# A change to a kernel

A Trainium2 kernel in raw Bass. Each change is traced through the code before it is run; then its result is given, and at the end why.

## The inputs

From the reference program:

~~~python
D_MODEL = 1024
BATCH = 1
SEQ = 1024
DEPTH = 1
DEC_BATCH = 8
DEC_SEQ = 4
PAST_LEN = 512
PAGE_SIZE = 128
NSA_HEADS = 8
NSA_KV_HEADS = 2
NSA_GROUP = NSA_HEADS // NSA_KV_HEADS
NSA_HEAD_DIM = 64
NSA_WIDTH = NSA_HEADS * NSA_HEAD_DIM
NSA_KV_WIDTH = NSA_KV_HEADS * NSA_HEAD_DIM
CMP_BLOCK = 32
CMP_STRIDE = 16
CMP_HIDDEN = 2 * NSA_HEAD_DIM
SEL_BLOCK = 64
SEL_TOPN = 16
WINDOW = 512
GLA_HEADS = 4
GLA_KEY_WIDTH = D_MODEL // 2
GLA_VAL_WIDTH = D_MODEL
GLA_DK = GLA_KEY_WIDTH // GLA_HEADS
GLA_DV = GLA_VAL_WIDTH // GLA_HEADS
GLA_GATE_RANK = 16
GLA_GATE_TAU = 16.0
GLA_CHUNK = 32
Q_BLOCK = 128
NORM_EPS = 1e-6
NEG_INF = -1e30
TINY = 1e-30
FORCE_BONUS = 1e4
IN_SIZES = (NSA_WIDTH, 6 * NSA_KV_WIDTH, 3 * NSA_HEADS, NSA_WIDTH, GLA_KEY_WIDTH, GLA_KEY_WIDTH, GLA_VAL_WIDTH, GLA_GATE_RANK, GLA_VAL_WIDTH, 2 * D_MODEL)
D_IN = NSA_WIDTH * 2 + 6 * NSA_KV_WIDTH + 3 * NSA_HEADS + 2 * GLA_KEY_WIDTH + 2 * GLA_VAL_WIDTH + GLA_GATE_RANK + 2 * D_MODEL
~~~

The reference program's inputs, by name, type and shape:

~~~text
x_prompt: float32 [1, 1024, 1024]
x_sample: float32 [8, 4, 1024]
cache_k_cmp: float32 [1, 40, 128, 2, 64]
cache_v_cmp: float32 [1, 40, 128, 2, 64]
cache_k_slc: float32 [1, 40, 128, 2, 64]
cache_v_slc: float32 [1, 40, 128, 2, 64]
cache_k_win: float32 [1, 8, 512, 2, 64]
cache_v_win: float32 [1, 8, 512, 2, 64]
state_gla: float32 [1, 8, 4, 128, 256]
page_table: int32 [8, 4]
norm_g: float32 [1, 1024]
w_in: float32 [1, 1024, 6952]
phi_k_pe: float32 [1, 32, 64]
phi_k_w1: float32 [1, 2048, 128]
phi_k_w2: float32 [1, 128, 64]
phi_v_pe: float32 [1, 32, 64]
phi_v_w1: float32 [1, 2048, 128]
phi_v_w2: float32 [1, 128, 64]
gla_alpha_up: float32 [1, 16, 512]
gla_alpha_b: float32 [1, 512]
gla_norm_g: float32 [1, 256]
w_branch_a: float32 [1, 512, 1024]
w_branch_b: float32 [1, 1024, 1024]
w_out: float32 [1, 1024, 1024]
final_norm_g: float32 [1024]
~~~

## The kernel

This version passes the check below. Parts that the changes do not touch are left out, as marked.

~~~python
from contextlib import ExitStack
import concourse.bass as bass
from concourse import mybir
F32 = mybir.dt.float32
FR = mybir.dt.float32r
I32 = mybir.dt.int32
ALU = mybir.AluOpType
ACT = mybir.ActivationFunctionType
AX = mybir.AxisListType.X
P = 128
D = 1024
KT = D // P
SEQ = 1024
# ... lines 14 to 16 left out
TILES = PT + 1
# ... lines 18 to 20 left out
H, G, R, HD = 8, 2, 4, 64
CB, CS = 32, 16
NCP = (SEQ - CB) // CS + 1
NCS = (PAST + DS - CB) // CS + 1
WIN = 512
GH, DK, DV = 4, 128, 256
# ... lines 27 to 36 left out
def hybrid_step(nc, a, outs):
# ... lines 38 to 47 left out
    def sem(name):
        if name not in sem_names:
            sem_names[name] = spare.pop() if spare else ctx.enter_context(
                nc.semaphore(name if stage == 0 else f"{name}_{stage}"))
        return sem_names[name]
# ... lines 53 to 59 left out
    def at(name, shape, offset, dt=F32):
        return nc.alloc_sbuf_tensor_at(name, shape, dt, offset=SB0 + offset)
    def linker(eng, name):
        s = sem(name)
        def link(ins):
            link_count[name] = link_count.get(name, 0) + 1
            ins.then_inc(s, 1)
            eng.wait_ge(s, link_count[name])
        return link
    with ctx:
        ps = ctx.enter_context(nc.psum_tensor("ps", [P, 8, 512], F32))
        ident = at("ident", [P, P], 0)
        tri = at("tri", [P, P], 512)
        small = at("small", [P, 256], 1024)
        gate = at("gate", [P, TILES, 24], 2048)
# ... lines 75 to 78 left out
        hH_all = at("hH", [P, 3, KT, NF], HH, FR)
        hL_all = at("hL", [P, 3, KT, NF], HH + 33792, FR)
        hH, hL = (tuple(x[:, n, :, :] for n in range(3)) for x in (hH_all, hL_all))
        RING = HH + 67584
# ... lines 83 to 85 left out
        REST = RING + 28672
# ... lines 87 to 95 left out
        rstd = small[:, 32:41]
# ... lines 97 to 106 left out
        NB = 4
# ... lines 108 to 138 left out
        FIRST = len(tiles)
# ... lines 140 to 145 left out
        tiles += [Tile("mb", f, w_cols(w_in, C_MRG + D + P * f)) for f in range(KT)]
# ... lines 147 to 159 left out
        class Ring:
            def __init__(self, tiles, raw, wH, wL, nraw, whole, of=""):
                self.tiles, self.raw, self.wH, self.wL, self.nraw, self.whole, self.of = tiles, raw, wH, wL, nraw, whole, of
            def load(self, eng, c):
                if c >= self.nraw:
                    eng.wait_ge(sem(f"{self.of}w_low"), c - self.nraw + 1)
                self.start(eng, c)
            def start(self, eng, c):
                t = self.tiles[c]
                view = self.raw[:, c % self.nraw, 0:t.kt * t.m].rearrange("p (k c) -> p k c", c=t.m)
                for rows, col, n, src in t.parts:
                    eng.dma_start(view[rows, :, col:col + n], src).then_inc(sem(f"{self.of}w_loaded{c % self.nraw}"), 16)
            def loaded(self, eng, c):
                eng.wait_ge(sem(f"{self.of}w_loaded{c % self.nraw}"),
                            16 * sum(len(t.parts) for t in self.tiles[c % self.nraw:c + 1:self.nraw]))
            def high(self, act, c):
                self.loaded(act, c)
                if c >= 2:
                    self.tile_done(act, c - 2)
                    act.wait_ge(sem(f"{self.of}w_low"), c - 1)
                n = self.tiles[c].kt * self.tiles[c].m
                nc.scalar.activation(self.wH[:, c % 2, 0:n], self.raw[:, c % self.nraw, 0:n], ACT.Copy)\
                    .then_inc(sem(f"{self.of}w_high"), 1)
            def low(self, dve, c):
                dve.wait_ge(sem(f"{self.of}w_high"), c + 1)
                if c >= 2:
                    self.tile_done(dve, c - 2)
                n = self.tiles[c].kt * self.tiles[c].m
                nc.vector.tensor_tensor(self.wL[:, c % 2, 0:n], self.raw[:, c % self.nraw, 0:n],
                                        self.wH[:, c % 2, 0:n].bitcast(F32), ALU.subtract).then_inc(sem(f"{self.of}w_low"), 1)
            def tile_done(self, eng, c):
                if c < self.whole:
                    eng.wait_ge(sem(f"{self.of}f_done"), c + 1)
                else:
                    eng.wait_ge(sem("u_done"), sum(len(t.thirds) for t in self.tiles[self.whole:c + 1]))
            def products(self, c, n, bank, xH, xL, k0=0, k1=KT):
                t = self.tiles[c]
                for k in range(k0, min(k1, t.kt)):
                    for i, (w, x) in enumerate(((self.wH, xH), (self.wH, xL), (self.wL, xH))):
                        mm = nc.tensor.matmul(ps[0:t.m, bank, 0:NF], w[:, c % 2, t.m * k:t.m * k + t.m],
                                              x[n][:, k, :], start=(k == 0 and i == 0),
                                              stop=(k == t.kt - 1 and i == 2))
                return mm
        ring = Ring(tiles, raw, wH, wL, 2, FIRST)
        qT = at("qT", [P, R, TOK], REST)
        kT = at("kT", [P, 2, TOK], REST + 16896)
        vtok = at("vtok", [P, TILES, 256], REST + 25344)
        kcT = at("kcT", [P, 2, TOK], REST + 34560)
        vT = at("vT", [P, 2, TOK], REST + 43008)
        x_all = at("x_all", [P, TILES, D], REST + 51456)
# ... lines 210 to 217 stand in the diff
        vc = at("vc", [P, P], REST + 83648)
        kcs = at("kcs", [P, DB, NCS], REST + 84160)
        vcs = at("vcs", [NCS, DB, P], REST + 85152)
        def fm_tile(j):
            return (kcT[:, 0, :], kcT[:, 1, :], kT[:, 0, :], kT[:, 1, :], vT[:, 0, :], vT[:, 1, :])[j]
        def gather_cmp(pool, n):
            if n >= NPG:
                pool.wait_ge(sem("pT_done"), n - NPG + 1)
            src = a[("cache_k_cmp", "cache_v_cmp")[n // DB]].rearrange("o n (s j) g d -> (o n s) (j g d)", j=4)
            pool.indirect_dma_start(pages[:, n % NPG, :], None, src,
                                    bass.IndirectOffsetOnAxis(ap=idx[:, n % DB:n % DB + 1], axis=0))\
                .then_inc(sem(f"page_loaded{n % NPG}"), 16)
        w1 = at("w1", [P, 16, P], REST + 43008)
        w1L = at("w1L", [P, 16, P], REST + 43008, FR)
        w1H = [at("w1Ha", [P, 8, P], RING + 8192, FR), at("w1Hb", [P, 8, P], REST + 96288, FR)]
        bsumw = at("bsumw", [P, P], REST + 79040)
        ones = small[:, 56:57]
        def load_w1(eng, kv):
            eng.dma_start(w1[:, :, :], a[("phi_k_w1", "phi_v_w1")[kv]][0].rearrange("(s p) c -> p s c", p=P))\
                .then_inc(sem("w1_loaded"), 16)
        def w1_high(act, kv):
            act.wait_ge(sem("w1_loaded"), 16 * (kv + 1))
            for j in range(2):
                nc.scalar.activation(w1H[j][:, :, :], w1[:, 8 * j:8 * j + 8, :], ACT.Copy).then_inc(sem("w1_high"), 1)
        def bias_rows(dve, link, kv):
            dve.wait_ge(sem("w1_loaded"), 16 * (kv + 1))
            if kv == 1:
                dve.wait_ge(sem("hid_done"), 1)
            for s in range(16):
                col = pe2[:, kv, s:s + 1]
                if s == 0:
                    ins = nc.vector.tensor_scalar(bsumw[:, :], w1[:, s, :], col, None, ALU.mult)
                else:
                    ins = nc.vector.scalar_tensor_tensor(out=bsumw[:, :], in0=w1[:, s, :], scalar=col, in1=bsumw[:, :],
                                                         op0=ALU.mult, op1=ALU.add)
                link(ins)
            dve.sem_inc(sem("bias_rows"), 1)
        def w1_low(dve, kv):
            for j in range(2):
                dve.wait_ge(sem("w1_high"), 2 * kv + j + 1)
                nc.vector.tensor_tensor(w1L[:, 8 * j:8 * j + 8, :], w1[:, 8 * j:8 * j + 8, :],
                                        w1H[j][:, :, :].bitcast(F32), ALU.subtract).then_inc(sem("w1_low"), 1)
        NU = 3 * NP
        NE = NU - NLATE
        unit = {"pe": 0, "act": 0, "dve": 0, "sp": 0}
        def unit_of(u):
            c, n = todo[u]
            return c, n, tiles[c], 3 - u % 2 if u < NE else 2
        def gated_before(u):
# ... lines 267 to 270 left out
            else:
                eng.wait_ge(sem("f_act"), u + 1)
        def slot_stored(eng, u):
            if u >= NSTG:
                eng.wait_ge(sem(f"p_stored{u % NSTG}"), 16 * (u // NSTG))
        def units(name, count):
            first = unit[name]
            unit[name] = min(NU, first + count)
            return range(first, unit[name])
        def pe_units(pe, count=1):
            for u in units("pe", count):
                c, n, t, bank = unit_of(u)
                if n == t.thirds[0]:
                    pe.wait_ge(sem("w_low"), c + 1)
                if u >= 2:
                    unit_out(pe, u - 2)
                if u >= NE:
                    unit_out(pe, u - 1)
                ring.products(c, n, bank, hH, hL).then_inc(sem("u_done"), 1)
        def act_units(act, count=1):
            for u in units("act", count):
                c, n, t, bank = unit_of(u)
                act.wait_ge(sem("u_done"), u + 1)
                slot_stored(act, u)
                func = ACT.Sigmoid if t.kind in ("za", "zb", "ma", "mb") else ACT.Copy
                nc.scalar.activation(stg[:, u % NSTG, :], ps[:, bank, 0:NF], func,
                                     scale=DK ** -0.5 if t.kind == "gq" else 1.0).then_inc(sem("f_act"), 1)
                if n == t.thirds[-1] and c + 2 < NT:
                    ring.high(act, c + 2)
        def dve_units(dve, count=1):
            for u in units("dve", count):
                c, n, t, bank = unit_of(u)
                if t.kind in ("za", "zb"):
                    dve.wait_ge(sem("f_act"), u + 1)
                    z, x = stg[:, u % NSTG, :], ps[:, bank, 0:NF]
                    if t.kind == "za":
                        ins = nc.vector.tensor_tensor(z, x, z, ALU.mult)
                    else:
                        ins = nc.vector.scalar_tensor_tensor(out=z, in0=x, scalar=gn_col[:, t.i % 2:t.i % 2 + 1], in1=z,
                                                             op0=ALU.mult, op1=ALU.mult)
                    ins.then_inc(sem("f_dve"), 1)
                if n == t.thirds[-1] and c + 2 < NT:
                    ring.low(dve, c + 2)
        def sp_units(sp, count=1):
            for u in units("sp", count):
                c, n, t, bank = unit_of(u)
                if n == t.thirds[0] and c + 3 < NT:
                    ring.load(sp, c + 3)
                unit_out(sp, u)
# ... lines 320 to 327 stand in the diff
        block = joined.enter_context(nc.Block())
        @block.tensor
        def _(pe):
# ... lines 331 to 341 stand in the diff
                if c >= 1:
                    pe.wait_ge(sem("w_low"), c + 1)
                if c >= 2:
                    pe.wait_ge(sem("t_act"), c - 1)
                for n in range(3):
                    mm = ring.products(c, n, 3 * (c % 2) + n, hH, hL)
                    if n < 2:
                        for t in keys_turned(c)[n:n + 1]:
                            turn_keys(t)
# ... lines 351 to 356 stand in the diff
                pe.wait_ge(sem("h_low"), 3)
                ring.products(0, 0, 0, hH, hL, 0, half)
                turn_x(3)
                turn_x(4)
                ring.products(0, 0, 0, hH, hL, half, KT)
                turn_x(5)
                pe.wait_ge(sem("w_low"), 2)
                ring.products(1, 0, 3, hH, hL, 0, half)
                turn_x(6)
# ... lines 366 to 371 stand in the diff
                pe.wait_ge(sem("h_low"), TILES)
                ring.products(1, 1, 4, hH, hL)
                ring.products(0, 2, 2, hH, hL).then_inc(sem("f_done"), 1)
                ring.products(1, 2, 5, hH, hL).then_inc(sem("f_done"), 1)
            def turn_keys(t):
                n = rows_of(t)
                if t == 0:
                    pe.wait_ge(sem("t_act"), NKEY)
                if t >= 1:
                    pe.wait_ge(sem("ktok_copied"), t)
                    pe.wait_ge(sem("v_copied"), t)
                for j in range(6):
                    mm = nc.tensor.transpose(ps[0:n, 6 + j // 4, P * (j % 4):P * (j % 4) + P],
                                             fm_tile(j)[:, P * t:P * t + n], ident[:, :])
                mm.then_inc(sem("tok_done"), 1)
            def turn_gates():
                for t in range(TILES):
                    n = rows_of(t)
                    mm = nc.tensor.transpose(ps[0:n, 7, 24 * t:24 * t + 24], gaT[0:24, P * t:P * t + n],
                                             ident[0:24, 0:24])
                mm.then_inc(sem("gate_done"), 1)
            pe.wait_ge(sem("consts"), 3)
            first_tiles()
            for c in range(2, FIRST):
                tile(c)
            pe.wait_ge(sem("t_act"), FIRST - 1)
            pe_units(pe)
            pe.wait_ge(sem("t_act"), FIRST)
            turn_gates()
            pe.wait_ge(sem("ga_low"), 1)
            pe_units(pe, 8)
        @block.gpsimd
        def _(pool):
            pool.memset(ssq, 1.0).then_inc(sem("consts"), 1)
            for m in (ident, tri):
                pool.memset(m[:, :], 0.0 if m is ident else 1.0).then_inc(sem("consts0"), 1)
            pool.wait_ge(sem("consts0"), 2)
            pool.affine_select(out=ident[:, :], in_=ident[:, :], compare_op=ALU.not_equal, fill=1.0,
                               base=0, pattern=[[-1, P]], channel_multiplier=1).then_inc(sem("consts"), 1)
            pool.affine_select(out=tri[:, :], in_=tri[:, :], compare_op=ALU.is_ge, fill=0.0,
                               base=0, pattern=[[1, P]], channel_multiplier=-1).then_inc(sem("consts"), 1)
            pool.dma_start(ab_col, a["gla_alpha_b"].rearrange("o (k p) -> p (o k)", p=P),
                           allow_slow_non_contiguous=True).then_inc(sem("vectors"), 16)
            pool.dma_start(gn_col, a["gla_norm_g"].rearrange("o (k p) -> p (o k)", p=P),
                           allow_slow_non_contiguous=True).then_inc(sem("vectors"), 16)
            for v, name in enumerate(("phi_k_pe", "phi_v_pe")):
                for par in range(2):
                    pool.dma_start(pe2[HD * par:HD * par + HD, v, :],
                                   a[name][0].rearrange("(s q) d -> q d s", q=2)[par],
                                   allow_slow_non_contiguous=True).then_inc(sem("vectors"), 16)
            pool.dma_start(pt_all, a["page_table"].rearrange("b g -> (b g)").unsqueeze(0)
                           .to_broadcast([P, DB * NPAGES])).then_inc(sem("table"), 16)
            for r in range(R):
                for g in range(G):
                    pool.memset(slope[:, G * r + g:G * r + g + 1], slope_of(r, g)).then_inc(sem("slopes"), 1)
            pool.wait_ge(sem("slopes"), H)
            for g in range(G):
                for r in range(R):
                    pool.memset(qs_col[HD * g:HD * g + HD, r:r + 1], -HD ** -0.5 / slope_of(r, g))\
                        .then_inc(sem("qscales"), 1)
                pool.wait_ge(sem("qscales"), R * (g + 1))
            for q in range(4):
                pool.iota(pbase[32 * q:32 * q + 32, :], pattern=[[0, 1]], base=0,
                          channel_multiplier=1).then_inc(sem("pbase"), 1)
                pool.wait_ge(sem("pbase"), q + 1)
            pool.memset(gS[64:128, :].bitcast(F32), 0.0).then_inc(sem("gS_zero"), 1)
            pool.wait_ge(sem("gS_zero"), 1)
            pool.wait_ge(sem("idx_ready"), 1)
            for n in range(NPG):
                gather_cmp(pool, n)
        @block.vector
        def _(dve):
            link = linker(dve, "dve_link")
            def variance(i):
                t0, t1 = norm_groups[i]
                dve.wait_ge(sem("squares"), t1)
                link(nc.vector.tensor_scalar(rstd[:, t0:t1], ssq[:, t0:t1], 1.0 / D, EPS, ALU.mult, ALU.add))
                dve.sem_inc(sem("var_ready"), 1)
            def normed(i):
                t0, t1 = norm_groups[i]
# ... lines 452 to 480 stand in the diff
            ring.low(dve, 1)
            low_of_h(3)
            variance(4)
            normed(4)
            low_of_h(4)
            variance(5)
            normed(5)
            low_of_h(5)
            low_of_h(6)
            low_of_h(7)
            low_of_h(8)
            dve.wait_ge(sem("table"), 16)
            dve.wait_ge(sem("pbase"), 4)
            for q in range(NPAGES):
                rr = slice(32 * q, 32 * q + 32)
                link(nc.vector.tensor_scalar(
                    idx[rr, :], pt_all[rr, :].rearrange("p (b g) -> p b g", g=NPAGES)[:, :, q],
                    32, None, ALU.mult))
                link(nc.vector.tensor_tensor(idx[rr, :], idx[rr, :], pbase[rr, :].to_broadcast([32, DB]), ALU.add))
            dve.sem_inc(sem("idx_ready"), 1)
            for c in range(FIRST):
                for t in keys_turned(c):
                    n = rows_of(t)
                    dve.wait_ge(sem("tok_done"), t + 1)
                    nc.vector.tensor_copy(ktok[0:n, t, :], ps[0:n, 6, :]).then_inc(sem("ktok_copied"), 1)
                ring.low(dve, c + 2)
            dve.wait_ge(sem("gS_zero"), 1)
            dve.wait_ge(sem("t_act"), FIRST)
            b = 3 * ((FIRST - 1) % 2)
            nc.vector.tensor_tensor(split3(gS[96:112, :]), ps[64:80, b:b + 3, 0:NF],
                                    split3(gS[64:80, :].bitcast(F32)), ALU.subtract).then_inc(sem("ga_low"), 1)
            dve.wait_ge(sem("vectors"), 16 * 6)
            link(nc.vector.memset(ones, 1.0))
            dve_units(dve, 5)
            bias_rows(dve, link, 0)
            w1_low(dve, 0)
            dve_units(dve, 4)
        @block.scalar
        def _(act):
            def squares(i):
                for t in range(*norm_groups[i]):
                    n = rows_of(t)
                    act.wait_ge(sem(f"x_loaded{t}"), 16)
                    if t >= 1:
                        act.wait_ge(sem("squares"), t)
                    nc.scalar.activation(junk1[0:n, 0:D], x_all[0:n, t, :], ACT.Square,
                                         accum_out=ssq[0:n, t:t + 1]).then_inc(sem("squares"), 1)
            def root(i):
                t0, t1 = norm_groups[i]
                act.wait_ge(sem("var_ready"), i + 1)
# ... lines 531 to 543 stand in the diff
            squares(0)
# ... lines 545 to 555 stand in the diff
            ring.high(act, 1)
            high_of_h(3)
            squares(4)
            root(4)
            high_of_h(4)
            squares(5)
            root(5)
            high_of_h(5)
            high_of_h(6)
            high_of_h(7)
            high_of_h(8)
            act.wait_ge(sem("qscales"), H)
            act.wait_ge(sem("gS_zero"), 1)
            for c in range(FIRST):
                for t in keys_turned(c):
                    n = rows_of(t)
                    act.wait_ge(sem("tok_done"), t + 1)
                    nc.scalar.activation(vtok[0:n, t, :], ps[0:n, 7, 0:256], ACT.Copy).then_inc(sem("v_copied"), 1)
                ring.high(act, c + 2)
                t = tiles[c]
                act.wait_ge(sem("f_done"), c + 1)
                if t.kind == "ga":
                    nc.scalar.activation(split3(gS[64:80, :]), ps[64:80, 3 * (c % 2):3 * (c % 2) + 3, 0:NF], ACT.Copy)\
                        .then_inc(sem("ga_high"), 1)
                    nc.scalar.activation(split3(gaT[:, :]), banks(c % 2, 32), ACT.Copy).then_inc(sem("t_act"), 1)
                    continue
                if t.kind == "q":
                    dst, scale = qT[:, t.i, :], qs_col[:, t.i:t.i + 1]
                else:
                    dst, scale = fm_tile(t.i), 1.0
                nc.scalar.activation(split3(dst), banks(c % 2, t.m), ACT.Copy, scale=scale).then_inc(sem("t_act"), 1)
            act_units(act)
            act.wait_ge(sem("gate_done"), 1)
            nc.scalar.activation(gate[:, 0:PT, :], ps[:, 7, 0:24 * PT].rearrange("p (t c) -> p t c", c=24),
                                 ACT.Sigmoid).then_inc(sem("gate_ready"), 1)
            nc.scalar.activation(gate[0:ST, PT, :], ps[0:ST, 7, 24 * PT:24 * PT + 24], ACT.Sigmoid)\
                .then_inc(sem("gate_ready"), 1)
            act_units(act, 4)
            w1_high(act, 0)
            act_units(act, 4)
        @block.sync
        def _(sp):
            def load_x(t):
                src = a["x_prompt"][0, P * t:P * t + P, :] if t < PT else \
# ... lines 600 to 606 stand in the diff
            load_x(3)
            load_x(4)
            ring.load(sp, 1)
            for t in range(5, TILES):
                load_x(t)
            ring.load(sp, 2)
            def store_tokens():
                for j, (pd, sd) in enumerate(((p_kc, s_kc), (p_vc, s_vc), (p_ks, s_ks), (p_kw, s_kw),
                                              (p_vs, s_vs), (p_vw, s_vw))):
                    src, col = (ktok, P * j) if j < 4 else (vtok, P * (j - 4))
                    win = j in (3, 5)
                    t0 = PT - WIN // P if win else 0
                    name = "ktok_stored" if j < 4 else "stored"
                    store(sp, pd[0, 0].rearrange("(t p) g d -> p t (g d)", p=P), src[:, t0:PT, col:col + P], name)
                    if not win:
                        store(sp, sd[0].rearrange("b s g d -> (b s) (g d)"), src[0:ST, PT, col:col + P], name)
                    else:
                        for b in range(DB):
                            store(sp, sd[0, b, WIN - DS:WIN].rearrange("s g d -> s (g d)"),
                                  src[DS * b:DS * b + DS, PT, col:col + P], name)
            for c in range(FIRST):
                ring.load(sp, c + 3)
                if c == 3:
                    for src, dst in ((a["cache_k_win"], s_kw), (a["cache_v_win"], s_vw)):
                        store(sp, dst[0, :, 0:WIN - DS].rearrange("b s g d -> b (s g d)"),
                              src[0, :, DS:WIN].rearrange("b s g d -> b (s g d)"))
            sp.wait_ge(sem("ktok_copied"), TILES)
            sp.wait_ge(sem("v_copied"), TILES)
            load_w1(sp, 0)
            store_tokens()
            sp.wait_ge(sem("gate_ready"), 2)
            sp_units(sp, 9)
        NX, ROW = 4 + G * NB, 33
        xH = at("xH", [P, NX, 8 * ROW], REST + 51200, FR)
        xr = at("xr0", [P, NX, 8 * ROW], REST + 63872)
        xL = at("xL", [P, NX, 8 * ROW], REST + 63872, FR)
        hid = at("hid", [P, 2, 2 * (64 + DB * NCS)], REST + 76544)
        w2 = at("w2", [P, 2, HD], REST + 100384)
        cbias = at("cbias", [P, 2], REST + 81536)
        NS2, NSH = DB * NCS, NB * NCS
        hid_reads = (8, 12, 20, 24)
        def turn_bank(n, par):
            return (6, 4)[n % 2] + par
        @block.tensor
        def _(pe):
            def turn(st):
                for n in range(NB * st, NB * st + NB):
                    pe.wait_ge(sem(f"page_loaded{n % NPG}"), 16 * (n // NPG + 1))
                    if n >= 2:
# ... lines 656 to 749 left out
        def page_of(copy, eng, par, n, name):
            eng.wait_ge(sem("pT_done"), n + 1)
            for g in range(G):
                ins = copy(xr[HD * par:HD * par + HD, 4 + NB * g + n % NB, :].rearrange(
# ... lines 754 to 756 left out
            ins.then_inc(sem("cX_" + name), 1)
# ... lines 758 to 762 left out
        def _(dve):
            link = linker(dve, "dve_link")
            def batches(st):
                if st >= 1:
                    dve.wait_ge(sem("hid_done"), st)
                for n in range(NB * st, NB * st + NB):
                    page_of(nc.vector.tensor_copy, dve, 0, n, "dve")
                    if n % 2 == 1:
                        dve.wait_ge(sem("cX_high"), n // 2 + 1)
                        nc.vector.tensor_tensor(pair(xL, n // 2), pair(xr, n // 2), pair(xH, n // 2).bitcast(F32),
                                                ALU.subtract).then_inc(sem("cX_low"), 1)
                        dve_units(dve)
            def kX_low(kv):
                dve.wait_ge(sem("kX_high"), kv + 1)
                for i in range(2):
                    ins = nc.vector.tensor_tensor(key_part(xL, i), key_part(xr, i), key_part(xH, i).bitcast(F32), ALU.subtract)
                ins.then_inc(sem("kX_low"), 1)
# ... lines 780 to 822 left out
            for g in range(G):
                rows = slice(HD * g, HD * g + HD)
                for r in range(R):
                    ins = nc.vector.tensor_scalar(kc[rows, r, g, 0:NCP], ps[rows, 1, 0:NCP], slope_of(r, g), None,
                                                  ALU.mult)
                ins.then_inc(sem("c2_copied"), 1)
# ... lines 829 to 852 left out
        def _(act):
            copy = lambda dst, src: nc.scalar.activation(dst, src, ACT.Copy)
# ... lines 855 to 864 left out
            def kX_high(kv):
                act.wait_ge(sem("kX_raw"), 8 * (kv + 1))
                for i in range(2):
                    ins = copy(key_part(xH, i), key_part(xr, i))
                ins.then_inc(sem("kX_high"), 1)
# ... lines 870 to 903 left out
            nc.scalar.activation(gS[0:16, :], gS[64:80, :].bitcast(F32), ACT.Copy).then_inc(sem("gS_ready"), 1)
# ... lines 905 to 917 left out
        oTn = at("oTn", [P, R, SEQ], REST + 34560)
        sP = at("sP", [P, G, NBLK * P], REST + 50944)
        dist = at("dist", [P, SEQ + P], REST + 75520)
        stat = at("stat", [P, 96], REST + 80128)
        Qb = at("Qb", [P, DB, 32], REST + 80512)
        cdist = at("cdist", [P, 2, 512], REST + 96288)
        pPT = at("pPT", [P, NPT, G, 512], REST + 100384)
        aupR = at("aupR", [P, GH * DK], RING + 8192)
        aupS = at("aupS", [P, GH * DK], REST + 81600, FR)
# ... lines 927 to 1001 left out
        og = at("og", [P, TILES, GH * DV], HH)
# ... lines 1003 to 1022 left out
        vh = [at("vh0", [P, TILES, DV], 199776), at("vh1", [P, TILES, DV], 70080)]
        gvT = [at("gvT0", [P, 2, TOK], HH), at("gvT1", [P, 2, TOK], 137024), at("gvT2", [P, 2, TOK], 162880)]
        ogs = at("ogs", [P, 2, 2 * DV], 149184)
        S = at("S", [P, 3, DV], 146112)
# ... lines 1027 to 1051 left out
        xr = at("xr", [P, 3, D], 174816)
        yy = at("yy", [P, 3, D], 187104)
        fg = at("fg", [P, D], 199392)
        jk = at("jk", [P, D], 203488)
        fst = small[:, 136:160]
        mixS = at("mixS", [P, KT, 3 * ST], HH + 33792, FR)
        ysum = at("ysum", [ST, D], 132672)
        ogv = og[:, :, :].rearrange("p t (h v) -> p t h v", h=GH)
        gsv, grv = (x.rearrange("p (t h) -> p t h", h=GH) for x in (gss, grs))
        norm_parts = [lambda x: x[:, 0:PT, 0:GH - 1], lambda x: x[:, 0:PT, GH - 1:GH], lambda x: x[0:ST, PT:TILES, :]]
# ... lines 1062 to 1096 left out
        def wo_high(act, j):
            act.wait_ge(wo_sem(j), 16 if j in (5, 6) else 16 * min(j + 1, 6))
            nc.scalar.activation(woH[j // 4][:, :, P * (j % 4):P * (j % 4) + P],
                                 wo_raw(j).rearrange("p (k c) -> p k c", c=P), ACT.Copy).then_inc(sem("wo_high"), 1)
        def wo_low(dve, j):
            dve.wait_ge(sem("wo_high"), j + 1)
            c = slice(P * (j % 4), P * (j % 4) + P)
            nc.vector.tensor_tensor(woL[j // 4][:, :, c], wo_raw(j).rearrange("p (k c) -> p k c", c=P),
                                    woH[j // 4][:, :, c].bitcast(F32), ALU.subtract).then_inc(sem("wo_low"), 1)
# ... lines 1106 to 1195 left out
        def log_sigmoid(dve, link, h):
            dve.wait_ge(sem("log1p_ready"), h + 1)
            zl = zl_of(h)
            link(nc.vector.scalar_tensor_tensor(out=zl[:, :], in0=zl[:, :], scalar=0.0, in1=ls_of(h),
                                                op0=ALU.min, op1=ALU.subtract))
# ... lines 1201 to 1215 left out
        def spans(dve, link, h):
# ... lines 1217 to 1222 left out
            link(tt(d[:, :, 3:12:8], d[:, :, 7:8].to_broadcast([P, PT, 2]), one[:, :, 0:4:3], ALU.mult))
            link(tt(d[:, :, 10:11], d[:, :, 2:3], d[:, :, 12:13], ALU.mult))
        def scaled(dst, src, h, c0, factors):
            n = factors.shape[2]
            return tt(dst, by_chunk(src)[:, :, c0:c0 + n, :], factors.unsqueeze(3).to_broadcast([P, PT, n, CH]), ALU.mult)
        def later_queries(link, h):
# ... lines 1229 to 1231 left out
            scaled(Q2[i][:, :, :].unsqueeze(2), qd[i], h, 3, d[:, :, 9:10]).then_inc(sem("elem_done"), 1)
        def tail_sums(link, h):
# ... lines 1234 to 1236 left out
            tt(seqs_of(kt[i]), seqs_of(ki[i]), ends.to_broadcast([P, DB, DS]), ALU.mult).then_inc(sem("tails_ready"), 1)
# ... lines 1238 to 1272 left out
        def turned(act, h, p):
# ... lines 1274 to 1277 left out
            if j < 4:
                ins = nc.scalar.activation(vh[h % 2][:, 2 * j:2 * j + 2, :],
                                           ps[:, bank, :].rearrange("p (t c) -> p t c", t=2), ACT.Copy)
            else:
                ins = nc.scalar.activation(vh[h % 2][:, PT, :], ps[:, bank, 0:DV], ACT.Copy)
            ins.then_inc(sem("gv_copied"), 1)
        def tail_keys(act, h, j):
            act.wait_ge(sem("w4_done"), 2 * h + j + 1)
            nc.scalar.activation(kt[h % 2][:, 512 * j:512 * j + 512], ps[:, 2 + j, :], ACT.Copy)\
# ... lines 1287 to 1571 left out
        def _(pool):
            link = linker(pool, "pool_link")
            for i in range(PT):
# ... lines 1575 to 1583 left out
                link(nc.gpsimd.tensor_tensor(v, v, slope[:, :].unsqueeze(2).to_broadcast([P, H, 64]), ALU.mult))
# ... lines 1585 to 1635 left out
            link(nc.gpsimd.tensor_copy(tris[:, :], tri[0:ST, 0:ST]))
# ... lines 1637 to 1653 left out
        def _(dve):
# ... lines 1655 to 1657 left out
            wide = lambda ap: ap.unsqueeze(2).to_broadcast([P, H, 64])
            def cmp_score(i):
# ... lines 1660 to 1670 left out
                nc.vector.tensor_tensor(v8(cD[:, i % 2, :]), v8(t), wide(m), ALU.subtract)\
# ... lines 1672 to 1699 left out
            def score(m):
                for p in range(parts_to[m - 1] if m else 0, parts_to[m]):
# ... lines 1702 to 1713 left out
                    b0 = SEQ if br == 1 and nk == 5 and c == 0 else SEQ - P * (nk - c)
                    for g in range(G):
                        low = mcol[:, 2 * (n % 8) + g:2 * (n % 8) + g + 1]
                        if c > 0:
                            dve.wait_ge(sem("scored"), 2 * p + g - 1)
                        nc.vector.tensor_tensor_reduce(
                            sP[:, g, P * (spot[n] + c):P * (spot[n] + c + w)], ps[:, 4 * upper(m) + g, P * f:P * (f + w)],
                            dist[:, b0:b0 + P * w], slope_of(r, g), 3e38 if c == 0 else low, ALU.add, ALU.min, low)\
# ... lines 1722 to 1755 left out
            def z_score(u):
                gp, br = ZU[u]
                low = zmin[u % 2]
# ... lines 1759 to 1761 left out
                if br == 2:
                    nc.vector.tensor_tensor_reduce(zSc[:, gp, :], ps[:, 3, 0:NCS], zcb, 1.0, 3e38, ALU.add, ALU.min, low)\
# ... lines 1764 to 1766 left out
                link(nc.vector.tensor_tensor_reduce(zS[:, 0:PAST], ps[:, 3, :], zb[:, br, 0:PAST], 1.0, 3e38, ALU.add,
                                                    ALU.min, low))
                nc.vector.tensor_tensor_reduce(zS[:, PAST:NK], zN[:, 2 * gp + br, :], znew[:, gp, :], 1.0, low, ALU.add,
                                               ALU.min, low).then_inc(sem("z_scored"), 1)
# ... lines 1771 to 1874 left out
            for a in range(1, M0, 2):
# ... lines 1876 to 1885 left out
                if a == 9:
# ... lines 1887 to 1889 left out
                    nc.vector.tensor_tensor(aupS[0:64, :], aupR[0:64, :], aupS[0:64, :].bitcast(F32), ALU.subtract)
# ... lines 1891 to 1897 left out
        def _(act):
            copy = lambda dst, src: nc.scalar.activation(dst, src, ACT.Copy)
# ... lines 1900 to 2060 left out
        def _(pe):
# ... lines 2062 to 2159 left out
            def turn(p):
# ... lines 2161 to 2166 left out
                for t in range(4 * j, min(4 * j + 4, TILES)):
# ... lines 2168 to 2221 left out
            for n, t in enumerate(order):
# ... lines 2223 to 2232 left out
                if n == TILES - 1:
# ... lines 2234 to 2236 left out
        def _(pool):
# ... lines 2238 to 2241 left out
            def o_rest(r):
                pool.wait_ge(sem("o_high"), r + 1)
                nc.gpsimd.tensor_tensor(oL[:, r, :], oF[:, r, :], oH[:, r, :].bitcast(F32), ALU.subtract)\
                    .then_inc(sem("o_low"), 1)
            def normed(h):
                pool.wait_ge(sem("g_rstd"), 1 if h + 1 < GH else 2)
                nc.gpsimd.tensor_tensor(ogv[:, 0:PT, h, :], ogv[:, 0:PT, h, :],
                                        grv[:, 0:PT, h].unsqueeze(2).to_broadcast([P, PT, DV]), ALU.mult)\
# ... lines 2250 to 2264 left out
        def _(dve):
            link = linker(dve, "dve_link")
            def masked(h, j):
# ... lines 2268 to 2270 left out
                tt(AT[:, 512 * j:512 * j + 512].rearrange("p (t i) -> p t i", t=4),
                   ps[:, j, :].rearrange("p (t i) -> p t i", t=4),
                   tri[:, :].unsqueeze(1).to_broadcast([P, 4, P]), ALU.mult).then_inc(sem("at_copied"), 1)
            def state(h, t):
# ... lines 2275 to 2279 left out
                if t >= 1:
# ... lines 2281 to 2284 left out
                    ins = nc.vector.scalar_tensor_tensor(out=dst, in0=S[:, t % 3, :], scalar=decs[h % 2][:, t, 10:11],
                                                         in1=u, op0=ALU.mult, op1=ALU.add)
                else:
                    ins = nc.vector.tensor_copy(dst, u)
                ins.then_inc(sem("S_ready"), 1)
            def sample(h):
                dve.wait_ge(sem("sA_done"), h + 1)
                link(tt(Km[:, :, :], ps[:, 3, 0:P].unsqueeze(1).to_broadcast([P, 2, P]),
                        bmt[:, :].unsqueeze(2).to_broadcast([P, 2, P]), ALU.mult))
# ... lines 2294 to 2338 left out
            for h in range(1, GH):
# ... lines 2340 to 2373 left out
                if not next1:
                    mring.low(dve, 0)
                    dve.wait_ge(sem("o_high"), R)
                    tt(oL[:, R - 1, :], oF[:, R - 1, :], oH[:, R - 1, :].bitcast(F32), ALU.subtract)\
                        .then_inc(sem("o_low_last"), 1)
                    mring.low(dve, 1)
# ... lines 2380 to 2392 left out
            def low_of_og(f):
                dve.wait_ge(sem("og_high"), f + 1)
                nc.vector.tensor_tensor(ogL[:, f, :], z_of("zb", f)[:, :], ogH[:, f, :].bitcast(F32),
                                        ALU.subtract).then_inc(sem("og_low"), 1)
            dve.wait_ge(sem("g_squares"), variance_after[0])
            variance(1)
            for c in range(KT):
# ... lines 2400 to 2415 left out
                mring.low(dve, c + 2)
            for f in range(KT):
# ... lines 2418 to 2424 left out
                if f + 2 < KT:
                    mring.low(dve, c + 2)
# ... lines 2427 to 2429 left out
                nc.vector.tensor_tensor(mixL[f][:, :], x, mixH[:, f, :].bitcast(F32), ALU.subtract)\
# ... lines 2431 to 2434 left out
            def y_add(n):
# ... lines 2436 to 2445 left out
                if n < TILES - 1:
# ... lines 2447 to 2453 left out
                nc.vector.tensor_scalar(fst[:, 20:21], fst[:, 19:20], 1.0 / D, EPS, ALU.mult, ALU.add)\
                    .then_inc(sem("half_var"), 1)
                dve.wait_ge(sem("y_done"), n + 1)
                nc.vector.tensor_tensor(y[:, 512:D], ps[:, b + 1, :], x[:, 512:D], ALU.add).then_inc(sem("y_added"), 1)
            def y_finish(n):
                m = rows_of(order[n])
                ss, r = fst[0:m, 2 * n:2 * n + 1], fst[0:m, 2 * n + 1:2 * n + 2]
                if n < TILES - 1:
                    dve.wait_ge(sem("y_squared"), n + 1)
                    nc.vector.tensor_scalar(r, ss, 1.0 / D, EPS, ALU.mult, ALU.add).then_inc(sem("y_var"), 1)
                else:
                    dve.wait_ge(sem("y_squared"), n + 2)
                    dve.wait_ge(sem("half_var"), 1)
                    nc.vector.scalar_tensor_tensor(out=r, in0=ss, scalar=1.0 / D, in1=fst[:, 20:21], op0=ALU.mult,
# ... lines 2468 to 2470 left out
                w = D if n < TILES - 1 else 512
                for c in range(0, D, w):
# ... lines 2473 to 2475 left out
            for n in range(TILES):
# ... lines 2477 to 2479 left out
        def _(act):
# ... lines 2481 to 2489 left out
            def output(h, t):
                act.wait_ge(sem("go_done"), ncore * h + t + 1)
                nc.scalar.activation(og[:, t, DV * h:DV * h + DV], ps[:, 6 + t % 2, 0:DV], ACT.Copy)\
# ... lines 2493 to 2500 left out
            def o_high(r):
                act.wait_ge(sem("o_gated"), r + 1)
                act.wait_ge(sem("oS_gated"), r + 1)
                nc.scalar.activation(oH[:, r, :], oF[:, r, :], ACT.Copy).then_inc(sem("o_high"), 1)
            def sample_output(h):
# ... lines 2506 to 2508 left out
                nc.scalar.activation(ogs[:, h % 2, :], ps[:, 6, :], ACT.Copy).then_inc(sem("go_copied"), 1)
# ... lines 2510 to 2512 left out
            for h in range(GH):
# ... lines 2514 to 2526 left out
                for t in range(PT):
# ... lines 2528 to 2536 left out
                    if not next1 and t >= 2:
                        if t < 6:
                            o_high(t - 2)
                        elif t == 7:
                            mring.high(act, 0)
                            mring.high(act, 1)
# ... lines 2543 to 2554 left out
            for h in range(GH):
                nc.scalar.activation(ogv[0:ST, PT, h, :], ogv[0:ST, PT, h, :], ACT.Copy,
                                     scale=grv[0:ST, PT, h:h + 1]).then_inc(sem("sample_normed"), 1)
            for c in range(KT):
                for f in turns[c]:
                    act.wait_ge(sem("og_cut"), 3 * f + 3)
                    nc.scalar.activation(ogH[:, f, :], z_of("zb", f)[:, :], ACT.Copy).then_inc(sem("og_high"), 1)
                mring.high(act, c + 2)
            for f in range(KT):
                if f + 2 < KT:
                    mring.high(act, KT + f + 2)
# ... lines 2566 to 2573 left out
                nc.scalar.activation(mixH[:, f, :], z_of("mb", f)[:, :], ACT.Copy).then_inc(sem("mix_high"), 1)
            act.wait_ge(sem("mix_high"), KT)
            act.wait_ge(sem("ogT_done"), 3 * KT)
            nc.scalar.activation(mixS[:, :, ST:2 * ST], mixH[:, :, SEQ:TOK].bitcast(F32), ACT.Copy)\
# ... lines 2578 to 2589 left out
            for n, t in enumerate(order):
                if t == PT:
# ... lines 2592 to 2594 left out
                    nc.scalar.activation(ysum[:, :], ps[ST:2 * ST, b:b + 2, :].rearrange("p a c -> p (a c)"), ACT.Copy)\
# ... lines 2596 to 2598 left out
                if n < TILES - 1:
                    y_square(yy[0:m, n % 3, :], ss, n + 1)
                else:
                    y_square(yy[:, n % 3, 0:512], fst[:, 19:20], n + 1)
                    y_square(yy[:, n % 3, 512:D], ss, n + 2)
# ... lines 2604 to 2606 left out
        def _(sp):
# ... lines 2608 to 2691 left out
            sp.dma_start(fg[:, :], a["final_norm_g"].unsqueeze(0).to_broadcast([P, D])).then_inc(sem("fg_loaded"), 16)
            for n, t in enumerate(order):
                if n + 3 < TILES:
# ... lines 2695 to 2698 left out
                w = D if n < TILES - 1 else 512
                for c in range(0, D, w):
# ... lines 2701 to 2709 left out
_INS = ["x_prompt", "x_sample", "cache_k_cmp", "cache_v_cmp", "cache_k_slc", "cache_v_slc", "cache_k_win",
        "cache_v_win", "state_gla", "page_table", "norm_g", "w_in", "phi_k_pe", "phi_k_w1", "phi_k_w2",
        "phi_v_pe", "phi_v_w1", "phi_v_w2", "gla_alpha_up", "gla_alpha_b", "gla_norm_g", "w_branch_a",
        "w_branch_b", "w_out", "final_norm_g"]
_OUTS = ([(1, SEQ, D), (DB, DS, D)] + [(1, 1, SEQ, G, HD)] * 4 + [(1, 1, WIN, G, HD)] * 2 + [(1, 1, GH, DK, DV)]
# ... lines 2715 to 2730 left out
~~~

## The check

Each version is built for the chip and then run in the instruction-level simulator with its race detector on. The run must end, and the outputs must be finite and agree with the reference within bounds. A version can fail by a data race, a semaphore race, a deadlock, NaN or inf, wrong values, a read of memory that it has not written, or a refusal by the build. The simulator fills memory that was never written with NaN and refuses most reads of bytes that still belong to an earlier tile.

## Change 1, to the kernel above

~~~diff
--- before.py
+++ after.py
@@ -210,8 +210,8 @@
         ktok = at("ktok", [P, TILES, 512], REST + 51456)
         NSTG = 5
         stg = at("stg", [P, NSTG, NF], REST + 89248)
-        ngb = at("ngb", [P, D], REST + 88320)
         junk1 = at("junk1", [P, D], REST + 92416)
+        grow1 = at("grow1", [1, D], REST + 101152)
         NPG = 4
         pages = at("pages", [P, NPG, 512], REST + 101152)
         kc = at("kc", [P, R, G, 64], REST + 81600)
@@ -320,8 +320,13 @@
                 sp.dma_start(spill_of(t.kind, t.i)[:, NF * n:NF * n + NF], stg[:, u % NSTG, :])\
                     .then_inc(sem(f"p_stored{u % NSTG}"), 16)
         norm_groups = ((0, 1), (1, 2), (2, 3), (3, 5), (5, 7), (7, TILES))
-        def x_bank(t):
-            return 6 - 2 * (t % 2)
+        def x_banks(t):
+            return (6, 7) if t == 0 else (4, 5) if t == 1 else (0, 3) if t == 2 else (4, 5) if t % 2 == 0 else (6, 7)
+        def xT_of(t):
+            b0, b1 = x_banks(t)
+            return ps[:, b0:b1 + 1:b1 - b0, :].rearrange("p b (k c) -> p b k c", c=P)
+        def by_bank(h):
+            return h.rearrange("p (b k) c -> p b k c", b=2)
         def keys_turned(c):
             return range(TILES)[2 * (c - NKEY):2 * (c - NKEY) + 2] if c >= NKEY else range(0)
         joined = ExitStack()
@@ -331,11 +336,10 @@
             def turn_x(t):
                 n = rows_of(t)
                 pe.wait_ge(sem("xn_ready"), t + 1)
-                if t >= 2:
-                    pe.wait_ge(sem("h_low"), t - 1)
-                b = x_bank(t)
+                if t >= 3:
+                    pe.wait_ge(sem("h_low"), t - 2 if t < 5 else t - 1)
                 for k in range(KT):
-                    mm = nc.tensor.transpose(ps[:, b + k // 4, P * (k % 4):P * (k % 4) + n],
+                    mm = nc.tensor.transpose(ps[:, x_banks(t)[k // 4], P * (k % 4):P * (k % 4) + n],
                                              x_all[0:n, t, P * k:P * k + P], ident[0:n, 0:n])
                 mm.then_inc(sem("xT_done"), 1)
             def tile(c):
@@ -351,6 +355,11 @@
                 mm.then_inc(sem("f_done"), 1)
             def first_tiles():
                 half = KT // 2
+                pe.wait_ge(sem("ng_loaded"), 16)
+                for j in range(2):
+                    mm = nc.tensor.matmul(ps[:, 1 + j, :], tri[0:1, :], grow1[:, 512 * j:512 * j + 512],
+                                          start=True, stop=True)
+                mm.then_inc(sem("ng_spread"), 1)
                 for t in range(3):
                     turn_x(t)
                 pe.wait_ge(sem("w_low"), 1)
@@ -366,6 +375,7 @@
                 ring.products(1, 0, 3, hH, hL, half, KT)
                 turn_x(7)
                 pe.wait_ge(sem("h_low"), 6)
+                pe.wait_ge(sem("xn_ready"), TILES)
                 ring.products(0, 1, 1, hH, hL, 0, half)
                 turn_x(8)
                 ring.products(0, 1, 1, hH, hL, half, KT)
@@ -452,29 +462,28 @@
                 dve.wait_ge(sem("sd_ready"), i + 1)
                 link(nc.vector.reciprocal(rstd[:, t0:t1], ssq[:, t0:t1]))
                 if i == 0:
-                    dve.wait_ge(sem("ng_loaded"), 16)
+                    dve.wait_ge(sem("ng_spread"), 1)
+                g_rows = ps[:, 1:3, :].rearrange("p b c -> p (b c)")
                 for t in range(t0, t1):
                     n = rows_of(t)
                     nc.vector.scalar_tensor_tensor(out=x_all[0:n, t, :], in0=x_all[0:n, t, :],
-                                                   scalar=rstd[0:n, t:t + 1], in1=ngb[0:n, :],
+                                                   scalar=rstd[0:n, t:t + 1], in1=g_rows[0:n, :],
                                                    op0=ALU.mult, op1=ALU.mult).then_inc(sem("xn_ready"), 1)
             def low_of_h(t):
-                b = x_bank(t)
                 dve.wait_ge(sem("h_high"), t + 1)
                 for x, c, w, off in pieces(t):
-                    ins = nc.vector.tensor_tensor(hL[x][:, :, c:c + w],
-                                                  ps[:, b:b + 2, :].rearrange("p b (k c) -> p (b k) c", c=P)[:, :, off:off + w],
-                                                  hH[x][:, :, c:c + w].bitcast(F32), ALU.subtract)
+                    ins = nc.vector.tensor_tensor(by_bank(hL[x][:, :, c:c + w]), xT_of(t)[:, :, :, off:off + w],
+                                                  by_bank(hH[x][:, :, c:c + w].bitcast(F32)), ALU.subtract)
                 ins.then_inc(sem("h_low"), 1)
             variance(0)
             normed(0)
             variance(1)
             normed(1)
-            low_of_h(0)
             variance(2)
             normed(2)
+            low_of_h(0)
+            ring.low(dve, 0)
             low_of_h(1)
-            ring.low(dve, 0)
             low_of_h(2)
             variance(3)
             normed(3)
@@ -531,13 +540,11 @@
                 act.wait_ge(sem("squares"), t1)
                 nc.scalar.activation(ssq[:, t0:t1], rstd[:, t0:t1], ACT.Sqrt).then_inc(sem("sd_ready"), 1)
             def high_of_h(t):
-                b = x_bank(t)
                 act.wait_ge(sem("xT_done"), t + 1)
                 for x, c, w, off in pieces(t):
-                    ins = nc.scalar.activation(hH[x][:, :, c:c + w],
-                                               ps[:, b:b + 2, :].rearrange("p b (k c) -> p (b k) c", c=P)[:, :, off:off + w],
-                                               ACT.Copy)
+                    ins = nc.scalar.activation(by_bank(hH[x][:, :, c:c + w]), xT_of(t)[:, :, :, off:off + w], ACT.Copy)
                 ins.then_inc(sem("h_high"), 1)
+            act.dma_start(grow1[:, :], a["norm_g"]).then_inc(sem("ng_loaded"), 16)
             act.wait_ge(sem("consts"), 1)
             nc.scalar.activation(rstd[:, TILES - 1:TILES], ssq[:, 0:1], ACT.Sqrt).then_inc(sem("table_ready"), 1)
             act.wait_ge(sem("table_ready"), 1)
@@ -545,11 +552,11 @@
             root(0)
             squares(1)
             root(1)
-            high_of_h(0)
             squares(2)
             root(2)
+            high_of_h(0)
+            ring.high(act, 0)
             high_of_h(1)
-            ring.high(act, 0)
             high_of_h(2)
             squares(3)
             root(3)
@@ -600,7 +607,6 @@
                     a["x_sample"].rearrange("b s d -> (b s) d")
                 sp.dma_start(x_all[0:rows_of(t), t, :], src).then_inc(sem(f"x_loaded{t}"), 16)
             load_x(0)
-            sp.dma_start(ngb[:, :], a["norm_g"][0].unsqueeze(0).to_broadcast([P, D])).then_inc(sem("ng_loaded"), 16)
             load_x(1)
             load_x(2)
             ring.load(sp, 0)
~~~

### Trace

1. The diff, hunk by hunk.
- Allocation: `ngb` [P, D] goes. `grow1` [1, D] arrives at `REST + 101152`, the offset of `pages`.
- `x_bank` becomes `x_banks`: t=0 (6,7), t=1 (4,5), t=2 (0,3), later even t (4,5), later odd t (6,7). `xT_of` and `by_bank` are new views.
- `turn_x`: the `h_low` wait starts at t=3, with value t-2 for t<5, else t-1.
- `first_tiles`: waits on `ng_loaded`, two matmuls write banks 1 and 2, the last increments `ng_spread`.
- PE waits `xn_ready >= TILES` before `products(0, 1, 1, ...)`.
- DVE: `normed` reads `ps[:, 1:3, :]` instead of `ngb`; `low_of_h` uses the new views; calls are reordered.
- ACT: `high_of_h` uses the new views; a DMA loads `grow1`.
- ACT calls are reordered.
- SP: the `ngb` load goes.

2. The new matmuls. Their moving operand is `grow1`, and `pe.wait_ge(sem("ng_loaded"), 16)` meets the single ACT DMA. The stationary operand is `tri[0:1, :]`. `pe.wait_ge(sem("consts"), 3)` precedes `first_tiles()`, and `consts` has three increments: the `ssq` memset and both `affine_select`s. With `pattern=[[1, P]], channel_multiplier=-1`, row 0 tests j - 0 >= 0, which holds everywhere, so the 1.0 from the memset stays. The product is `norm_g` on 128 partitions. K=1, M=128, N=512 fp32 fills exactly one bank each, with `start=True`. One increment on the second matmul suffices: the Trainium skill, page "PSUM — Partial Sum Buffer", states that matmuls start and complete in program order. The DMA source `a["norm_g"]` was formerly indexed `[0]` to reach a row, so it is [1, D] like `grow1`.

3. Does `grow1` collide with other tensors? It takes 4096 bytes, 101152 to 105248, inside `pages` (4 × 512 × 4 = 8192 bytes). `pages` is first written by `gather_cmp` after `pool.wait_ge(sem("idx_ready"), 1)`. DVE raises `idx_ready` after `normed(0)`, which waited on `ng_spread`, so the PE read of `grow1` has completed. `stg` ends at 89248 + 5 × 352 × 4 = 96288 (NF = 352 from 33792 = 3 × 8 × NF × 4), and `junk1` ends at 96512. Neither reaches 101152.

4. Operand legality in `normed`. `in0` is SBUF, `in1` is PSUM, the scalar is an SBUF pointer: one PSUM tensor input, which the same PSUM page allows for VectorE. `g_rows` is 1024 contiguous fp32 across banks 1 and 2; the unchanged code already reads `ps[64:80, b:b + 3, 0:NF]` over several banks, and a page note on trn2 permits multi-bank reads in one instruction. `xT_of(2)` is `ps[:, 0:4:3, :]`, banks 0 and 3, an element step of 1536 in the partition. For (6,7) it is `6:8:1`. The shapes are [P, 2, 4, w] on both sides, three free dims. Index k maps to bank `k // 4`, column `k % 4`, matching `(b k)` in `by_bank`.

5. Bank reuse by the transposes. `h_low` counts t+1 after `low_of_h(t)`, which itself waited on `h_high >= t+1`, so it covers the ACT read as well.
- t=0, 1, 2: banks (6,7), (4,5), (0,3), all first uses; no wait is needed.
- t=3: banks (6,7), last user t=0, waits `h_low >= 1`.
- t=4: banks (4,5), last user t=1, waits `h_low >= 2`.
- t=5: banks (6,7), last user t=3, waits 4.
- t=6: banks (4,5), last user t=4, waits 5.
- t=7: last user t=5, waits 6. t=8: last user t=6, waits 7.
Each value equals the count of the bank's previous reader.

6. Projections into banks that now hold x or g.
- Bank 0: `products(0, 0, 0, ...)` follows `pe.wait_ge(sem("h_low"), 3)`, so t=2 has been read out.
- Bank 3: `products(1, 0, 3, ...)` comes later on PE, behind that same wait. No transpose after t=2 touches banks 0 or 3, so the split accumulation groups keep their written-bits.
- Bank 1: `products(0, 1, 1, ...)` follows the new `xn_ready >= TILES`; `xn_ready` gets one increment per tile, 9 in all (TILES = 9: tiles 0 to 8), each on a reader of `g_rows`.
- Bank 2: `products(0, 2, 2, ...)` comes after that wait too.
- Banks 4 and 5: `products(1, 1, 4, ...)` and `products(1, 2, 5, ...)` follow `h_low >= TILES`, covering t=8.
- Banks 6 and 7: last read for t=7, also covered before `turn_keys`.

7. Two engines on one bank at once? Banks 1 and 2 are read by DVE alone during the norm; ACT first reads them after `f_done`, which comes after the wait in step 6. In the x banks ACT reads first and DVE reads after `h_high`. PE writes bank 0 or 3 while DVE reads 1 and 2, which are separate banks.

8. Can the new order deadlock? ACT runs squares and roots 0 to 2, which need only `x_loaded` and `var_ready`. DVE runs `variance` and `normed` 0 to 2, needing `squares`, `sd_ready` and `ng_spread`; PE gives `ng_spread` after `consts` and the ACT DMA, issued first on that queue. PE turns t=0 to 2 without `h_low`. Then `high_of_h(0)`, `ring.high(act, 0)` (needs `ring.load(sp, 0)`, issued unconditionally), `high_of_h(1)`, `high_of_h(2)`, each matched by the DVE call in the same order. PE gets `w_low` 1 and `h_low` 3.
The new wait `xn_ready >= 9` needs `normed(5)`. On DVE it follows `low_of_h(4)` and `variance(5)`; on ACT `squares(5)` and `root(5)` follow `high_of_h(4)`, needing `xT_done >= 5` from `turn_x(4)`, issued earlier on PE. `x_loaded8` is issued on SP before `ring.load(sp, 2)`, the first load with a wait. Also `turn_x(7)` already waited `xn_ready >= 8`, and tile 8 is the next instruction of `normed(5)`. No cycle forms.

9. Semaphores and neighbours. `ng_loaded` has one DMA and one waiter at 16; its former DVE wait is replaced by the chain through `ng_spread`, with one increment and one waiter. Groups 1 to 5 read `g_rows` after the wait at i=0 on the same queue. The removed SP line carried no wait. On DVE, `normed(2)` writes `x_all` and `low_of_h(0)` writes `hL`, disjoint bytes. The definitions of `sem`'s spare list and of `pieces` are partly left out and are not judged.

10. Values. The gain now passes through a float32 matmul against exact ones with a single term. The Trainium skill does not say how exact such a product is; the operands are plain `F32`, not `FR`, and any rounding is a small relative change to g.

11. Weighing. No fault certain on any schedule was found. The riskiest new access is PE overwriting bank 1 while DVE still reads `g_rows`, closed by `pe.wait_ge(sem("xn_ready"), TILES)`; next is `pages` over `grow1`, closed by the chain `ng_spread` to `idx_ready`. What remains is the build's handling of the one-row fp32 matmul and the stepped bank slice. The version is expected to pass.

Verdict before the run: it passes the check (chance of passing: 85 in 100).

### Result

The version passed the check. It also gave the right result on a Trainium2 chip.

## Why change 1 passed

A near version failed with a data race:

~~~text
PsumBankConflict: PSUM bank conflict (core 0): DVE READ(ps) and the earlier Activation READ(ps) both use PSUM bank 1, partitions 0-31, and nothing orders them: the earlier instruction is Activation instruction #23 and engine DVE is only synchronized with Activation instructions through #21.
Prior Instruction I-1620 : ACT Activation wait:S[ng_spread]>=1 out=[dt.float32@ngb_69_set:[[1024, 128], [1, 1024]]] in=[dt.float32@ps_set+512:[[4096, 128], [1, 1024]], 0, 1, 0] func=ActivationFunctionType.Copy  update:S[ng_copied]++1
[cut]
~~~

From that version to this one:

~~~diff
--- before.py
+++ after.py
@@ -211,5 +211,4 @@
         NSTG = 5
         stg = at("stg", [P, NSTG, NF], REST + 89248)
-        ngb = at("ngb", [P, D], REST + 88320)
         junk1 = at("junk1", [P, D], REST + 92416)
         grow1 = at("grow1", [1, D], REST + 101152)
@@ -377,5 +376,5 @@
                 turn_x(7)
                 pe.wait_ge(sem("h_low"), 6)
-                pe.wait_ge(sem("ng_copied"), 1)
+                pe.wait_ge(sem("xn_ready"), TILES)
                 ring.products(0, 1, 1, hH, hL, 0, half)
                 turn_x(8)
@@ -465,7 +464,5 @@
                 if i == 0:
                     dve.wait_ge(sem("ng_spread"), 1)
-                if i == 5:
-                    dve.wait_ge(sem("ng_copied"), 1)
-                g_rows = ps[:, 1:3, :].rearrange("p b c -> p (b c)") if i < 5 else ngb
+                g_rows = ps[:, 1:3, :].rearrange("p b c -> p (b c)")
                 for t in range(t0, t1):
                     n = rows_of(t)
@@ -569,7 +566,4 @@
             root(4)
             high_of_h(4)
-            act.wait_ge(sem("ng_spread"), 1)
-            nc.scalar.activation(ngb[:, :], ps[:, 1:3, :].rearrange("p b c -> p (b c)"), ACT.Copy)\
-                .then_inc(sem("ng_copied"), 1)
             squares(5)
             root(5)
~~~

The change puts the gain in PSUM banks 1 and 2 and keeps it there through all six norm groups. It holds because those banks have one user at a time. PE writes them and increments `ng_spread`; DVE alone reads `g_rows`; PE overwrites bank 1 only after `pe.wait_ge(sem("xn_ready"), TILES)`, which counts all 9 reading instructions.

The deciding rule is in the Trainium skill, page "PSUM — Partial Sum Buffer": two engines on one bank and quadrant at once collide, reads against reads included, and readers mostly get wrong data. The message applies the same rule.

The near version added a second reader: `nc.scalar.activation(ngb[:, :], ps[:, 1:3, :]...)`, instruction I-1620, waiting on `ng_spread` alone. The message names it against a DVE read of bank 1, partitions 0-31. That read is likely the `scalar_tensor_tensor` of `normed(4)`: `if i < 5` still sends it to PSUM, its last wait on ACT is `sd_ready` from `root(4)`, and DVE waits on `ng_copied` only at `i == 5`. `root(4)`, `high_of_h(4)`, then the copy fit #21 and #23.

The same DVE read stands in the passing version, where ACT first reads banks 1 and 2 after `f_done`, behind the `xn_ready` wait. The near version on a chip: not run.

The trace in hindsight. Step 7 decided it: banks 1 and 2 have DVE as sole reader during the norm, the property the near version broke. Step 6 closed the overwrite of bank 1.

Step 4 is right in "three free dims": [P, 2, 4, w] has three, so the shape claim stands. 

Steps 4 and 5 rested on the left-out `pieces`; step 2 inferred the shape of `norm_g`; step 9 left `sem`'s spare list unjudged. The result settles the doubts of steps 10 and 11: the build takes the one-row fp32 matmul and the stepped bank slice, and values agree, on a chip too.

To carry over. When a change keeps data in PSUM banks across several instructions, list every engine that touches those banks, readers included, and find the wait that orders each pair. A ScalarE read and a VectorE read of one bank and quadrant need ordering as much as a write does.
